# A change to a kernel

A Trainium2 kernel in raw Bass. Each change is traced through the code before it is run; then its result is given, and at the end why.

## The inputs

From the reference program:

~~~python
D_MODEL = 2048
BATCH = 1
SEQ = 512
DEPTH = 2
D_MIX = D_MODEL
N_GROUPS = 4
GROUP_W = D_MIX // N_GROUPS
ROPE_THETA = 500000.0
NORM_EPS = 1e-6
Q_BLOCK = 128
RW_HEAD = 64
RW_HEADS = GROUP_W // RW_HEAD
RW_DECAY_LORA = 32
RW_A_LORA = 32
RW_V_LORA = 32
RW_GN_EPS = 64e-5
RW_COLS = 3 * GROUP_W + RW_DECAY_LORA + RW_A_LORA
ML_HEADS = 4
ML_HEAD = GROUP_W // ML_HEADS
ML_CONV = 4
ML_CHUNK = 64
ML_COLS = 4 * GROUP_W + 2 * ML_HEADS
MLA_HEADS = 4
MLA_V = GROUP_W // MLA_HEADS
MLA_NOPE = 128
MLA_ROPE = 64
MLA_QK = MLA_NOPE + MLA_ROPE
MLA_Q_LORA = 384
MLA_KV_LORA = 256
MLA_COLS = MLA_Q_LORA + MLA_KV_LORA + MLA_ROPE
DA_HEADS = 4
DA_V = GROUP_W // DA_HEADS
DA_QK = DA_V // 2
DA_ROT = DA_QK // 4
DA_COLS = 3 * GROUP_W
IN_WIDTHS = (D_MIX, RW_COLS, ML_COLS, MLA_COLS, DA_COLS)
N_IN = sum(IN_WIDTHS)
kernel_name = 'hybrid_rwkv7_mlstm_mla_diffattn_parallel_heads'
~~~

The reference program's inputs, by name, type and shape:

~~~text
x: float32 [1, 512, 2048]
norm_g: float32 [2, 2048]
w_in: float32 [2, 2048, 7944]
w_out: float32 [2, 2048, 2048]
branch_beta: float32 [2, 4]
rw_mu: float32 [2, 1600]
rw_w0: float32 [2, 512]
rw_w_up: float32 [2, 32, 512]
rw_a0: float32 [2, 512]
rw_a_up: float32 [2, 32, 512]
rw_v0: float32 [1, 512]
rw_v_dn: float32 [1, 512, 32]
rw_v_up: float32 [1, 32, 512]
rw_k_k: float32 [2, 512]
rw_k_a: float32 [2, 512]
rw_r_k: float32 [2, 8, 64]
rw_ln_w: float32 [2, 512]
rw_ln_b: float32 [2, 512]
ml_conv_w: float32 [2, 4, 1024]
ml_conv_b: float32 [2, 1024]
ml_i_b: float32 [2, 4]
ml_f_b: float32 [2, 4]
ml_norm_g: float32 [2, 512]
mla_q_norm_g: float32 [2, 384]
mla_kv_norm_g: float32 [2, 256]
mla_w_q_b: float32 [2, 384, 768]
mla_w_kv_b: float32 [2, 256, 1024]
mla_q_g: float32 [2, 192]
mla_k_g: float32 [2, 192]
da_q_g: float32 [2, 64]
da_k_g: float32 [2, 64]
da_lq1: float32 [2, 64]
da_lk1: float32 [2, 64]
da_lq2: float32 [2, 64]
da_lk2: float32 [2, 64]
da_sub_g: float32 [2, 128]
~~~

## The kernel

This version passes the check below. Parts that the changes do not touch are left out, as marked.

~~~python
from contextlib import ExitStack
import math
import numpy as np
import concourse.bass as bass
from concourse import mybir
BF16 = mybir.dt.bfloat16
F32 = mybir.dt.float32
F32R = mybir.dt.float32r
ALU = mybir.AluOpType
ACT = mybir.ActivationFunctionType
AX = mybir.AxisListType.X
P = 128
D, T, DEPTH = 2048, 512, 2
NT = T // P
KT = D // P
G = 512
EPS = 1e-6
GN_EPS = 64e-5
HEADS = 4
RW_CHUNK = 64
NCH = T // RW_CHUNK
LEVELS = (2, 4, 8, 16, 32)
MASKED = -1e30
Z0 = 0
RW0 = D
RW_COLS = 3 * G + 64
# ... lines 27 to 29 left out
N_IN = DA0 + 3 * G
LANE = 32
PIECES = (
# ... lines 33 to 44 left out
NG = len(PIECES)
TOKEN_MAJOR = (G_MLV, G_DAV)
KV1, KPE_LORA, GATES = (4 * G_MISC + j for j in range(3))
STEPS = NG * KT
EARLY_K = 12
OUT_PARTS = ((0, EARLY_K), (EARLY_K, KT))
OUT = [(4 * q + c, c, k, k == k0, k == k1 - 1) for q, (k0, k1) in enumerate(OUT_PARTS) for c in range(4) for k in range(k0, k1)]
TAIL = 4 * (len(OUT_PARTS) - 1)
TAIL_K = KT - EARLY_K
EARLY = sum(q < TAIL for q, *_ in OUT)
ALL_STEPS = STEPS + len(OUT)
HI_FIRST, HI_LAST = 2 * KT, STEPS + EARLY + 4
N_RAW, N_SPLIT = 6, 4
SPLIT_AHEAD = STEPS + EARLY + 2
LOADED_AHEAD = SPLIT_AHEAD + N_RAW
Y_LOADS = STEPS - KT + 3 + N_RAW + N_SPLIT
def tiles_of(g):
    return 3 if g == G_MISC else 4
ROWS_OF_MEAN = (slice(0, 3), slice(3, 4))
PROJ_TILES = [(n, m) for n in range(STEPS) for m in range(tiles_of(n // KT))]
OUT_TILES = [(n, m) for n in range(STEPS, STEPS + EARLY) for m in range(4)]
FILL = dict(
# ... lines 67 to 83 left out
N_PAR = _at
CONST = {}
_at = 0
for _name, _n in (("ident", P), ("ones", P), ("bones", P), ("eps", 2),
                  ("mask_b", P), ("mask_k", P), ("levels", 5 * 64), ("level1", 64), ("reset", T),
                  ("eye64", 64),
                  ("neg", P), ("rot_mla", 64), ("cos_mla", T), ("sin_mla", T),
                  ("cos_da", T), ("sin_da", T),
                  ("causal", P), ("sel_u", 4 * P), ("sel_f", 4 * P), ("sel_u4", 4)):
    CONST[_name] = (_at, _n)
    _at += _n
N_CONST = _at
ALWAYS = CONST["mask_b"][0]
RW_CONST = (ALWAYS, CONST["neg"][0])
LA_CONST = (CONST["rot_mla"][0], CONST["cos_da"][0])
DA_CONST = (CONST["cos_da"][0], CONST["causal"][0])
ML_CONST = (CONST["causal"][0], N_CONST)
SWAPPED = np.concatenate([np.arange(8, 16), np.arange(0, 8), np.arange(16, 64)])
def constants():
    c = np.zeros((P, N_CONST), np.float32)
    def put(name, a):
        c[:a.shape[0], CONST[name][0]:CONST[name][0] + a.shape[1]] = a
    r, q = np.arange(P)[:, None], np.arange(P)[None, :]
    put("ident", np.eye(P))
    put("ones", np.ones((P, P)))
    same = r // 64 == q // 64
    put("bones", same * 1.0)
    put("eps", np.tile(np.array([[EPS, GN_EPS]]), (P, 1)))
# ... lines 112 to 118 left out
    put("reset", np.tile((np.arange(T) % RW_CHUNK != 0) * 1.0, (P, 1)))
# ... lines 120 to 122 left out
    def tables(rot):
        inv = theta ** (-np.arange(0, rot, 2, dtype=np.float32) / np.float32(rot))
        ang = np.arange(T, dtype=np.float32)[:, None] * inv[None, :]
        return np.cos(ang).T.astype(np.float32), np.sin(ang).T.astype(np.float32)
# ... lines 127 to 129 left out
    def rotation(n, half, block):
        m = np.zeros((n, n), np.float32)
        for b in range(0, n, block):
            for j in range(half):
                m[b + half + j, b + j] = -1.0
                m[b + j, b + half + j] = 1.0
        return m
    put("rot_mla", np.concatenate([rotation(64, 32, 64)] * 2))
    cs, sn = tables(16)
    cd, sd = np.ones((P, T), np.float32), np.zeros((P, T), np.float32)
    for b in (0, 64):
        cd[b:b + 16], sd[b:b + 16] = np.concatenate([cs, cs]), np.concatenate([-sn, sn])
    put("cos_da", cd)
    put("sin_da", sd)
    put("causal", (r <= q) * 1.0)
    su, sf, s4 = np.zeros((36, 4 * P)), np.zeros((100, 4 * P)), np.zeros((36, 4))
    for h in range(HEADS):
        su[h, h * P:(h + 1) * P], su[32 + h, h * P:(h + 1) * P] = 1.0, -1.0
        sf[64 + h, h * P:(h + 1) * P] = 1.0
        s4[h, h], s4[32 + h, h] = 1.0, -1.0
    put("sel_u", su)
    put("sel_f", sf)
    put("sel_u4", s4)
    return c
def parameters(given):
    table = np.zeros((P, DEPTH, N_PAR + 4), np.float32)
    def put(name, layer, values, at=0):
        first = COLS[name]
        table[at:at + values.shape[1], layer, first:first + values.shape[0]] = values.T
    for layer in range(DEPTH):
        for name in ("rw_w0", "rw_a0", "rw_k_k", "rw_k_a", "rw_ln_w", "rw_ln_b", "rw_r_k", "ml_conv_w", "ml_conv_b",
                     "ml_norm_g", "mla_q_norm_g", "mla_kv_norm_g", "da_sub_g", "norm_g"):
            put(name, layer, given[name][layer].reshape(-1, P))
        put("rw_v0", layer, given["rw_v0"][0].reshape(-1, P))
        put("rw_mu", layer, given["rw_mu"][layer, :3 * G].reshape(-1, P))
        table[0:64, layer, COLS["rw_mu"] + 12] = given["rw_mu"][layer, 3 * G:]
        for name in ("mla_q_g", "mla_k_g"):
            table[:, layer, COLS[name]] = given[name][layer, :P]
            for at in (0, 64):
                table[at:at + 64, layer, COLS[name] + 1] = given[name][layer, P:]
        for name in ("da_q_g", "da_k_g"):
            for half in range(2):
                put(name, layer, given[name][layer:layer + 1], 64 * half)
                put(name + "_swapped", layer, given[name][layer:layer + 1, SWAPPED], 64 * half)
        for at, name in ((0, "ml_i_b"), (32, "ml_f_b")):
            put("gate_bias", layer, given[name][layer:layer + 1], at)
        for j, name in enumerate(("da_lq1", "da_lk1", "da_lq2", "da_lk2")):
            table[0:64, layer, COLS["lambdas"] + j] = given[name][layer]
        table[:, layer, N_PAR:] = given["branch_beta"][layer]
    return table
def planned():
    left, plan = PROJ_TILES + OUT_TILES, {}
    def place(name, h=0, j=0, through=None):
        if through is None:
            n = FILL[name][h] if isinstance(FILL[name], tuple) else FILL[name]
        else:
            n = sum(step < (through + 1) * KT for step, _ in left)
        plan[name, h, j] = left[:n]
        del left[:n]
        assert name[:3] == "da_" or all(step < STEPS for step, _ in plan[name, h, j]), name
# ... lines 190 to 242 left out
PLAN = planned()
def tiles_before(g):
    return 4 * g - (g > G_MISC)
def out_end(q):
    return STEPS + sum(r <= q for r, *_ in OUT)
def z_tile(tile):
    return 4 * (G_Z_RW, G_Z_ML, G_Z_LA, G_Z_DA)[tile // 4] + tile % 4
def build(nc, a, out):
    with ExitStack() as ctx:
        def sb(name, shape, dt=F32):
            return ctx.enter_context(nc.sbuf_tensor(name, shape, dt))
        def sem(name):
            return ctx.enter_context(nc.semaphore(name))
# ... lines 256 to 268 left out
        ARENA = 24528
        arena = sb("arena", [P, ARENA])
        def carve(at, *shape):
            n = int(np.prod(shape))
            assert at + n <= ARENA, (at, n)
            v = arena[:, at:at + n]
            if len(shape) == 2:
                v = v.rearrange("p (a b) -> p a b", a=shape[0])
            if len(shape) == 3:
                v = v.rearrange("p (a b c) -> p a b c", a=shape[0], b=shape[1])
            return v
        class Region:
            def __init__(self, at=0):
                self.at = at
            def __call__(self, *shape):
                v = carve(self.at, *shape)
                self.at += int(np.prod(shape))
                return v
        def const(name, region=None, first=0):
            at, n = CONST[name]
            return (always if region is None else region)[:, at - first:at - first + n]
        ps_proj = ctx.enter_context(nc.psum_tensor("ps_proj", [P, 4, 512], F32))
        ps = ctx.enter_context(nc.psum_tensor("ps", [P, 4, 512], F32))
        p_dram = nc.dram_tensor("projected", (4 * NG, P, T), F32, kind="Internal").ap()
        y_hi_dram = nc.dram_tensor("gated_hi", (EARLY_K, P, T), F32, kind="Internal").ap()
        y_lo_dram = nc.dram_tensor("gated_lo", (EARLY_K, P, T), F32, kind="Internal").ap()
        x_dram = out[0].rearrange("(i p) d -> p i d", p=P)
        ident, ones, bones = const("ident"), const("ones"), const("bones")
        eps_col, gn_eps_col = const("eps")[:, 0:1], const("eps")[:, 1:2]
        x_tok = carve(ARENA - NT * D, NT, D)
        def col(name, j=0):
            return par[:, COLS[name] + j:COLS[name] + j + 1]
        beta = par[:, N_PAR:N_PAR + 4]
# ... lines 302 to 316 left out
        rg = Region()
# ... lines 318 to 352 left out
        rg = Region()
# ... lines 354 to 376 left out
        rg = Region()
# ... lines 378 to 395 left out
        assert rg.at <= ARENA - NT * D, rg.at
        rg = Region()
        above_rw = Region(ml_early)
        ml_const = above_rw(ML_CONST[1] - ML_CONST[0])
        ml_lanes = above_rw(2, T)
        ml_gt, ml_sg = ml_lanes[:, 0, :], ml_lanes[:, 1, :]
        ml_in = rg(2, T + 3)
        ml_acc = rg(2, T)
        ml_sil = rg(2, T)
        ml_v = rg(NT, G)
        ml_ucol = rg(NT, 4)
        ml_m, ml_nf = rg(T), rg(T)
        ml_w = rg(NT, T)
        ml_s = rg(NT, T)
        ml_h, ml_den, ml_sq = rg(T), rg(T), rg(T)
        ml_o, ml_oe, ml_rs = rg(T), rg(T), rg(T)
        ml_z, ml_yo, ml_e = rg(T), rg(T), rg(T)
        assert rg.at <= ml_early, rg.at
        causal = const("causal", ml_const, ML_CONST[0])
        sel_u, sel_f = const("sel_u", ml_const, ML_CONST[0]), const("sel_f", ml_const, ML_CONST[0])
        sel_u4 = const("sel_u4", ml_const, ML_CONST[0])
        carry = ones[:, 0:1].to_broadcast([P, T])
        s_setup, s_masks_ready = sem("setup_loaded"), sem("masks_ready")
        s_params_loaded = sem("params_loaded")
        s_x_loaded = [sem(f"x_loaded_{i}") for i in range(NT)]
        s_hi_split = sem("hi_split")
# ... lines 422 to 513 left out
        s_ml_gate_cleared = sem("ml_gate_cleared")
        s_ml_gate_loaded = sem("ml_gate_loaded")
        s_ml_cleared = sem("ml_cleared")
        s_ml_ucol_mm = sem("ml_ucol_mm")
# ... lines 518 to 521 left out
        s_ml_conv = sem("ml_conv")
        s_ml_conv_tanh = sem("ml_conv_tanh")
        s_ml_qk_ready = sem("ml_qk_ready")
        s_ml_gate_abs = sem("ml_gate_abs")
        s_ml_gate_log = sem("ml_gate_log")
        s_ml_gates = sem("ml_gates")
        s_ml_u_mm = sem("ml_u_mm")
        s_ml_max = sem("ml_max")
        s_ml_w_exp = sem("ml_w_exp")
        s_ml_scores_mm = sem("ml_scores_mm")
        s_ml_s_ready = sem("ml_s_ready")
        s_ml_num_mm = sem("ml_num_mm")
        s_ml_h_sq = sem("ml_h_sq")
# ... lines 535 to 558 left out
        def steps_of_weights():
            for g, pieces in enumerate(PIECES):
                for k in range(KT):
                    yield "w_in", k, pieces
            for _, c, k, *_ in OUT:
                yield "w_out", k, [(c * G, G)]
# ... lines 565 to 570 left out
        for layer in range(DEPTH + 1):
# ... lines 572 to 579 left out
            with nc.Block() as block:
# ... lines 581 to 628 left out
                def _(pe):
# ... lines 630 to 659 left out
                    def out_product(n, i, bank):
                        _, _, k, first, last_k = OUT[n - STEPS]
                        w1, w2 = w_hi[:, n % N_SPLIT, :], w_lo[:, n % N_SPLIT, :]
                        y1, y2 = h_hi[:, k, i * P:(i + 1) * P], h_lo[:, k, i * P:(i + 1) * P]
                        for j, (lhsT, rhs) in enumerate(((y1, w1), (y1, w2), (y2, w1))):
                            last = mm(bank[:, i, :], lhsT, rhs, start=(first and j == 0),
                                      stop=(last_k and j == 2))
                        if i == 3:
                            last.then_inc(s_split_used, 1)
                        elif last_k:
                            last.then_inc(s_out_done, 1)
                    def out_early(n, i):
                        q, c, k, first, _ = OUT[n - STEPS]
                        if i == 0:
                            pe.wait_ge(s_raw_split, base + n + 1)
                            if c == 0:
                                pe.wait_ge(s_y_loaded[k // 3], 32)
                        if first:
                            if q:
                                pe.wait_ge(s_out_added, tail * 16 + 4 * (q - 1) + i + 1)
                            elif i == 0:
                                pe.wait_ge(s_proj_copied, tiles_before(NG))
                        out_product(n, i, ps_proj)
                    def fill(name, h=0, j=0):
                        for n, m in PLAN[name, h, j]:
                            (project if n < STEPS else out_early)(n, m)
# ... lines 686 to 747 left out
                    def turn_probs(n, probs, pt, v, h, name):
                        for j in range(NT):
                            for i in range(j, NT):
                                last = turn(ps[:, j, i * P:(i + 1) * P], probs[:, i, j * P:(j + 1) * P], ident)
                        last.then_inc(s_probs_turned, 1)
                        fill(name, h)
                        pe.wait_ge(s_probs_t_copied, NT * (n + 1))
                        for j in range(NT):
                            last = mm(ps[:, 0, j * P:T], v[:, j, h * P:(h + 1) * P], pt[:, j, j * P:T],
                                      start=(j == 0), stop=(j == NT - 1))
                        last.then_inc(s_pv_done, 1)
# ... lines 759 to 971 left out
                        if hp == 0:
                            fill("to_z_rw")
                        fill("rw_gate", hp)
                    fill("to_mlo")
                    fill("ml_first")
                    pe.wait_ge(s_y_ready, 8)
                    pe.wait_ge(s_ml_gate_loaded, 16 * 4)
                    for i in range(NT):
                        last = mm(ps[:, 3, 4 * i:4 * i + 4], ml_gt[0:36, i * P:(i + 1) * P], sel_u4[0:36, :],
                                  start=True, stop=True)
                    last.then_inc(s_ml_ucol_mm, 1)
                    pe.wait_ge(s_ml_ucol_ready, 1)
                    for h in range(HEADS):
                        if h:
                            pe.wait_ge(s_y_ready, 8 + h)
                        mm(ps[:, 0, :], sel_u[0:36, h * P:(h + 1) * P], ml_gt[0:36, :], start=True, stop=True)
                        mm(ps[:, 1, :], sel_f[64:100, h * P:(h + 1) * P], ml_gt[64:100, :], start=True, stop=True
                           ).then_inc(s_ml_u_mm, 1)
                        fill("ml_qk", h)
                        pe.wait_ge(s_ml_max, h + 1)
                        pe.wait_ge(s_ml_qk_ready, h + 1)
                        for i in range(NT):
                            last = mm(ps[:, i, i * P:T], ml_acc[:, 1, i * P:(i + 1) * P], ml_acc[:, 0, i * P:T],
                                      start=True, stop=True)
                        last.then_inc(s_ml_scores_mm, 1)
# ... lines 997 to 1054 left out
                def _(act):
                    counts = [0]
                    def link(ins):
                        counts[0] += 1
                        ins.then_inc(s_act_order, 1)
                        act.wait_ge(s_act_order, counts[0])
# ... lines 1061 to 1074 left out
                    def high_part(at_all):
                        act.wait_ge(s_raw_loaded[at_all % N_RAW], raw_target[at_all])
                        if at_all >= N_SPLIT:
                            act.wait_ge(s_split_used, at_all - N_SPLIT + 1)
                        width = widths[at_all]
                        nc.scalar.activation(w_hi[:, at_all % N_SPLIT, 0:width], raw[:, at_all % N_RAW, 0:width], ACT.Copy
                                             ).then_inc(s_hi_by_act, 1)
                    def fill(name, h=0, j=0):
                        for n, m in PLAN[name, h, j]:
                            if n < STEPS and n % KT == KT - 1:
                                evacuate(n // KT, m)
                            if m == tiles_of(n // KT if n < STEPS else 0) - 1 and n + N_SPLIT < HI_FIRST:
                                high_part(base + n + N_SPLIT)
                    def wait_stored(g):
                        for m in range(4):
                            act.wait_ge(s_stored[m], 16 * (g + 1 - (m == 3 and g >= G_MISC)))
                    def load_z(tile, z):
                        act.dma_start(z, p_dram[z_tile(tile)]).then_inc(s_z_loaded, 16)
                    def tanh_z(n, z, e):
                        act.wait_ge(s_z_loaded, 16 * (n + 1))
                        if n % 4 and n < EARLY_K:
                            act.wait_ge(s_y_kept, 32 * n)
                        nc.scalar.activation(e, z, ACT.Tanh, scale=0.5).then_inc(s_z_tanh, 1)
                    def keep_y(n, tile, yo, z, e):
                        act.wait_ge(s_y_ready, n + 1)
                        if n % 4 < 3:
                            load_z(tile + 1, z)
                        act.wait_ge(s_y_halves, n + 1)
                        act.dma_start(y_hi_dram[tile], e).then_inc(s_y_kept, 16)
                        act.dma_start(y_lo_dram[tile], yo).then_inc(s_y_kept, 16)
                    def rstd(dst, src, n, eps):
                        link(nc.scalar.activation(dst, src, ACT.Ln, scale=1.0 / n, bias=eps))
                        return nc.scalar.activation(dst, dst, ACT.Exp, scale=-0.5)
                    if not tail:
                        act.dma_start(always[:], a["const"][:, 0:ALWAYS]).then_inc(s_setup, 16)
                        act.dma_start(neg_f32, a["const"][:, CONST["neg"][0]:CONST["neg"][0] + P]).then_inc(s_setup, 16)
                        act.dma_start(par_all[:], a["params"]).then_inc(s_params_loaded, 16)
                    squares = [0]
                    def square_x(i, c, n):
                        squares[0] += 1
                        nc.scalar.activation(x_junk[:, 0:n], x_tok[:, i, c * n:(c + 1) * n], ACT.Square,
                                             accum_out=ms_parts[:, i, c:c + 1]).then_inc(s_x_squared, 1)
                        act.wait_ge(s_x_squared, squares[0])
                    def root_of_mean(n, tiles):
                        act.wait_ge(s_x_squares, n + 1)
                        nc.scalar.activation(rs_x[:, tiles], ms[:, tiles], ACT.Sqrt, scale=1.0 / D, bias=EPS).then_inc(s_x_mean, 1)
                    def copy_mean(n, tiles):
                        cols = slice(tiles.start * P, tiles.stop * P)
                        act.wait_ge(s_rs_mm, n + 1)
                        nc.scalar.activation(rs_b[:, cols], ps_proj[:, n, cols], ACT.Copy).then_inc(s_rs_ready, 1)
                    def keep_x(c, tiles=slice(0, NT)):
                        act.wait_ge(s_out_added, 4 * c + tiles.stop)
                        act.dma_start(x_dram[:, tiles, c * G:(c + 1) * G], x_tok[:, tiles, c * G:(c + 1) * G]
                                      ).then_inc(s_out_kept, 16)
# ... lines 1129 to 1166 left out
                    for k in range(KT):
# ... lines 1168 to 1173 left out
                        if k > 3:
                            fill("begin", 0, k)
                    act.dma_start(la_const, a["const"][:, LA_CONST[0]:LA_CONST[1]]).then_inc(s_la_loaded, 16)
                    for k in range(3):
                        by_head = a["mla_w_q_b"][layer, k * P:(k + 1) * P, :].rearrange("p (h c) -> p h c", h=HEADS)
                        act.dma_start(la_wq[:, k, :].rearrange("p (h c) -> p h c", h=HEADS), by_head[:, :, 0:P]).then_inc(s_la_loaded, 16)
                        act.dma_start(la_wq_pe[:, k, :].rearrange("p (h c) -> p h c", h=HEADS), by_head[:, :, P:192]).then_inc(s_la_loaded, 16)
                    act.dma_start(la_wkv, a["mla_w_kv_b"][layer].rearrange("(k p) n -> p k n", p=P)).then_inc(s_la_loaded, 16)
                    fill("to_misc")
# ... lines 1183 to 1190 left out
                    link(nc.scalar.activation(la_rs[:, 1, :], ps[:, 1, :], ACT.Ln, scale=1.0 / 256, bias=EPS))
                    nc.scalar.activation(la_rs, la_rs, ACT.Exp, scale=-0.5).then_inc(s_la_rs_ready, 1)
                    act.wait_ge(s_da_lam_mm, 1)
                    nc.scalar.activation(lam2, ps[:, 3, 0:2], ACT.Exp).then_inc(s_da_lam_exp, 1)
                    fill("la_sums")
                    if tail:
# ... lines 1197 to 1201 left out
                    def copy_turned(n, pt, name):
                        act.wait_ge(s_probs_turned, n + 1)
                        for j in range(NT):
                            nc.scalar.activation(pt[:, j, j * P:T], ps[:, j, j * P:T], ACT.Copy).then_inc(s_probs_t_copied, 1)
                        fill(name, n % HEADS)
                    for h in range(HEADS):
# ... lines 1208 to 1219 left out
                        link(nc.scalar.activation(la_rq, ps[:, 3, 0:NT], ACT.Ln, scale=1.0 / 192, bias=EPS))
                        nc.scalar.activation(la_rskq, la_rskq, ACT.Exp, scale=-0.5).then_inc(s_la_rs_ready, 1)
                        fill("la_qk", h)
                        act.wait_ge(s_row_max, h + 1)
                        for i in range(NT):
                            nc.scalar.activation(la_p[:, i, 0:(i + 1) * P], ps[:, i, 0:(i + 1) * P], ACT.Exp, scale=la_rq[:, i:i + 1], bias=la_mx[:, i:i + 1], accum_out=la_sum[:, i:i + 1]).then_inc(s_probs_exp, 1)
                        fill("la_probs", h)
                        if h:
# ... lines 1228 to 1236 left out
                    act.wait_ge(s_y_kept, 32 * 4)
                    act.dma_start(rw_const, a["const"][:, RW_CONST[0]:RW_CONST[1]]).then_inc(s_rw_first_loaded, 16)
                    act.dma_start(rw_wup[0:32, :], a["rw_w_up"][layer]).then_inc(s_rw_first_loaded, 16)
                    act.dma_start(rw_wup[32:64, :], a["rw_a_up"][layer]).then_inc(s_rw_first_loaded, 16)
                    if mixes_v:
                        act.dma_start(rw_vup[64:96, :], a["rw_v_up"][layer - 1]).then_inc(s_rw_first_loaded, 16)
                        act.dma_start(rw_vdn, a["rw_v_dn"][layer - 1].rearrange("(k p) r -> p k r", p=P)).then_inc(s_rw_first_loaded, 16)
                    act.dma_start(ml_const, a["const"][:, ML_CONST[0]:ML_CONST[1]]).then_inc(s_ml_gate_loaded, 16)
                    act.wait_ge(s_ml_gate_cleared, 1)
                    by_lane = p_dram[GATES, 0:2 * LANE].rearrange("(j r) t -> r j t", j=2)
                    act.dma_start(ml_lanes[0:4], by_lane[0:4]).then_inc(s_ml_gate_loaded, 16)
                    act.dma_start(ml_lanes[32:36], by_lane[4:8]).then_inc(s_ml_gate_loaded, 16)
                    fill("to_v")
                    wait_stored(G_V)
# ... lines 1251 to 1253 left out
                    act.wait_ge(s_ml_gate_abs, 1)
                    link(nc.scalar.activation(ml_sg[32:36, :], ml_sg[32:36, :], ACT.Exp, scale=-1.0))
                    nc.scalar.activation(ml_sg[32:36, :], ml_sg[32:36, :], ACT.Ln, bias=1.0).then_inc(s_ml_gate_log, 1)
                    act.wait_ge(s_rw_shifted, 1)
                    nc.scalar.activation(rw_lora[0:32, 1:T + 1], rw_lora[0:32, 1:T + 1], ACT.Tanh).then_inc(s_rw_lora_tanh, 1)
                    fill("to_k")
                    wait_stored(G_K)
                    act.dma_start(rw_in[:, 0, 1:T + 1], p_dram[4 * G_R]).then_inc(s_rw_rk_loaded, 16)
                    act.dma_start(rw_in[:, 1, 1:T + 1], p_dram[4 * G_K]).then_inc(s_rw_rk_loaded, 16)
                    act.wait_ge(s_ml_gates, 1)
                    act.dma_start(ml_gt[64:68, :], ml_gt[32:36, :]).then_inc(s_ml_gate_loaded, 16)
                    fill("rw_first")
                    for hp in range(4):
                        act.wait_ge(s_rw_lora_mm, hp + 1)
                        link(nc.scalar.activation(rw_t[:, 0, :], ps[:, 0, :], ACT.Tanh, scale=0.5, bias=half_w0[:, hp:hp + 1]))
                        ins = nc.scalar.activation(rw_t[:, 1, :], ps[:, 1, :], ACT.Tanh, scale=0.5, bias=half_a0[:, hp:hp + 1])
                        if mixes_v:
# ... lines 1271 to 1278 left out
                        link(nc.scalar.activation(rw_wm, rw_cm, ACT.Exp))
                        nc.scalar.activation(rw_wi, rw_c, ACT.Exp, scale=-1.0).then_inc(s_rw_decay_exp, 1)
                        act.wait_ge(s_rw_kk_sum, hp + 1)
                        nc.scalar.activation(rw_nr, ps[:, 3, :], ACT.Sqrt).then_inc(s_rw_kk_root, 1)
# ... lines 1283 to 1340 left out
                    wait_stored(G_MLO)
                    act.wait_ge(s_ml_cleared, 1)
                    act.dma_start(ml_v, p_dram[4 * G_MLV:4 * G_MLV + 4].rearrange("j p t -> p j t")).then_inc(s_ml_first_loaded, 16)
                    def load_ml_qk(h):
                        act.dma_start(ml_in[:, 0, 3:T + 3], p_dram[4 * G_MLQ + h]).then_inc(s_ml_qk_loaded, 16)
                        act.dma_start(ml_in[:, 1, 3:T + 3], p_dram[4 * G_MLK + h]).then_inc(s_ml_qk_loaded, 16)
                    def load_ml_o(h):
                        act.dma_start(ml_o, p_dram[4 * G_MLO + h]).then_inc(s_ml_o_loaded, 16)
                    load_ml_qk(0)
                    load_ml_o(0)
                    for h in range(HEADS):
                        if h == 0:
                            fill("ml_first")
                        act.wait_ge(s_ml_conv, h + 1)
                        if h < HEADS - 1:
                            load_ml_qk(h + 1)
                        nc.scalar.activation(ml_sil, ml_acc, ACT.Tanh, scale=0.5).then_inc(s_ml_conv_tanh, 1)
                        act.wait_ge(s_ml_o_loaded, 16 * (h + 1))
                        nc.scalar.activation(ml_oe, ml_o, ACT.Tanh, scale=0.5).then_inc(s_ml_o_tanh, 1)
                        if h < HEADS - 1:
                            act.wait_ge(s_ml_o_tanh, h + 1)
                            load_ml_o(h + 1)
                        if h:
                            tanh_z(8 + h, ml_z, ml_e)
                        fill("ml_qk", h)
                        act.wait_ge(s_ml_max, h + 1)
                        link(nc.scalar.activation(ml_nf, ml_nf, ACT.Exp))
                        for i in range(NT):
                            nc.scalar.activation(ml_w[:, i, i * P:T], ml_w[:, i, i * P:T], ACT.Exp, scale=-1.0).then_inc(s_ml_w_exp, 1)
                        fill("ml_s", h)
                        if h == 0:
                            fill("to_z_ml")
                            wait_stored(G_Z_ML)
# ... lines 1374 to 1381 left out
                    def load_da_qk(h):
                        act.dma_start(da_in[:, 0, :], p_dram[4 * G_DAQ + h]).then_inc(s_da_loaded, 16)
                        act.dma_start(da_in[:, 1, :], p_dram[4 * G_DAK + h]).then_inc(s_da_loaded, 16)
                    def load_da_swapped(h):
                        for b in (0, 64):
                            for to, of in ((b, b + 8), (b + 8, b)):
                                act.dma_start(da_sw[to:to + 8], p_dram[4 * G_DAQ + h:4 * G_DAK + h + 1:4, of:of + 8].rearrange("s p t -> p s t")
                                              ).then_inc(s_da_swapped, 16)
                    def square_qk(h):
                        act.wait_ge(s_da_loaded, 32 * (h + 1))
                        link(nc.scalar.activation(da_sq, da_in, ACT.Square))
                        link(nc.scalar.activation(da_g[:, 0, :], da_in[:, 0, :], ACT.Copy, scale=col("da_q_g")))
                        nc.scalar.activation(da_g[:, 1, :], da_in[:, 1, :], ACT.Copy, scale=col("da_k_g")).then_inc(s_da_squared, 1)
                        if h < HEADS - 1:
                            act.wait_ge(s_da_squared, h + 1)
                            load_da_qk(h + 1)
                    fill("to_dak")
                    wait_stored(G_DAK)
                    load_da_qk(0)
                    act.dma_start(da_const, a["const"][:, DA_CONST[0]:DA_CONST[1]]).then_inc(s_da_first_loaded, 16)
                    act.dma_start(x_tok, x_dram if tail else a["x"][0].rearrange("(i p) d -> p i d", p=P)
                                  ).then_inc(s_x_prefetched, 16)
# ... lines 1404 to 1410 left out
                    for h in range(HEADS):
                        act.wait_ge(s_da_sums, h + 1)
                        link(nc.scalar.activation(da_rsk, ps[:, 1, :], ACT.Ln, scale=1.0 / 64, bias=EPS))
                        link(nc.scalar.activation(da_rq, ps[:, 0, 0:2 * NT], ACT.Ln, scale=1.0 / 64, bias=EPS))
                        nc.scalar.activation(da_rskq, da_rskq, ACT.Exp, scale=-0.5).then_inc(s_da_rs_ready, 1)
                        if h == 0:
                            fill("da_sums", h)
                        for half in range(2):
# ... lines 1419 to 1423 left out
                            for b in range(4):
                                i = 2 * half + b // 2
                                nc.scalar.activation(da_p[:, b, 0:(i + 1) * P], ps[:, b, 0:(i + 1) * P], ACT.Exp, scale=da_rq[:, 4 * half + b:4 * half + b + 1], bias=da_mx[:, b:b + 1], accum_out=da_sum[:, b:b + 1]).then_inc(s_da_probs_exp, 1)
                        if h == 0:
                            fill("da_half", h)
# ... lines 1429 to 1431 left out
                        if h < HEADS - 1:
                            square_qk(h + 1)
                        act.wait_ge(s_pv_done, HEADS + h + 1)
                        nc.scalar.activation(da_osq, ps[:, 0, :], ACT.Square).then_inc(s_da_osq_ready, 1)
                        act.wait_ge(s_da_osum_mm, h + 1)
# ... lines 1437 to 1441 left out
                def _(dve):
                    counts = [0]
                    v = nc.vector
                    def link(ins):
                        counts[0] += 1
                        ins.then_inc(s_dve_order, 1)
                        dve.wait_ge(s_dve_order, counts[0])
                    MUL, ADD, SUB, MAX, MIN = ALU.mult, ALU.add, ALU.subtract, ALU.max, ALU.min
                    def gate(n, j, z, e, yo, y):
# ... lines 1451 to 1459 left out
                        if n < EARLY_K:
                            link(v.tensor_copy(e.bitcast(F32R), yo))
                            v.tensor_tensor(yo.bitcast(F32R), yo, e, SUB).then_inc(s_y_halves, 1)
                    def add_tile(q, i, bank):
                        if i < 3:
                            dve.wait_ge(s_out_done, (3 * (q - TAIL) if q >= TAIL else 12 * tail + 3 * q) + i + 1)
                        else:
                            dve.wait_ge(s_split_used, (tail_base if q >= TAIL else base) + out_end(q))
                        part = x_tok[:, i, (q % 4) * G:(q % 4 + 1) * G]
                        v.tensor_tensor(part, part, bank[:, i, :], ADD).then_inc(s_out_added, 1)
# ... lines 1470 to 1486 left out
                    def inverse_root(n, tiles):
                        n_tiles = tiles.stop - tiles.start
                        dve.wait_ge(s_x_squared, 12 + tiles.stop if tail else 2 * tiles.stop)
                        v.tensor_reduce(ms[:, tiles], ms_parts[:, tiles, 0:pieces_of_x], AX, ADD).then_inc(s_x_squares, 1)
                        dve.wait_ge(s_x_mean, n + 1)
                        link(v.reciprocal(rs_x[:, tiles], rs_x[:, tiles]))
                        v.tensor_tensor(rs_diag[:, tiles, :], ident[:, None, :].to_broadcast([P, n_tiles, P]), rs_x[:, tiles, None].to_broadcast([P, n_tiles, P]), MUL).then_inc(s_rs_diag, 1)
# ... lines 1494 to 1505 left out
                    def scale_h(k):
                        dve.wait_ge(s_x_turned, k + 1)
                        if k >= 4:
                            dve.wait_ge(s_h_split, k - 3)
                        v.scalar_tensor_tensor(out=h_whole[:, k % 4, :], in0=ps[:, k % 4, :], scalar=col("norm_g", k), in1=rs_b, op0=MUL, op1=MUL).then_inc(s_h_scaled, 1)
                    dve.wait_ge(s_rs_ready, 2)
                    scale_h(0)
                    for k in range(KT):
                        if k + 1 < KT:
                            scale_h(k + 1)
                        dve.wait_ge(s_h_hi_ready, k + 1)
                        v.tensor_tensor(h_lo[:, k, :], h_whole[:, k % 4, :], h_hi[:, k, :].bitcast(F32), SUB).then_inc(s_h_split, 1)
                    dve.wait_ge(s_la_loaded, 16 * 12)
                    link(v.tensor_tensor(la_sq, la_in, la_in, MUL))
# ... lines 1520 to 1531 left out
                    def row_maxima(mx, banks, scales):
                        for b, i in banks:
                            link(v.tensor_reduce(mx[:, b:b + 1], ps[:, b, 0:(i + 1) * P], AX, MAX))
                        return v.scalar_tensor_tensor(out=mx, in0=mx, scalar=-1.0, in1=scales, op0=MUL, op1=MUL)
# ... lines 1536 to 1564 left out
                    def shift(x, mu, rows_=slice(0, P)):
                        link(v.tensor_tensor(rw_d[rows_, :], x[rows_, 0:T], x[rows_, 1:T + 1], SUB))
                        return v.scalar_tensor_tensor(out=x[rows_, 1:T + 1], in0=rw_d[rows_, :],
                                                      scalar=mu[rows_, :], in1=x[rows_, 1:T + 1], op0=MUL, op1=ADD)
# ... lines 1569 to 1572 left out
                    link(v.memset(rw_v[:, :, 0:1], 0.0))
                    gates, forget = slice(0, 36), slice(32, 36)
                    dve.wait_ge(s_ml_gate_cleared, 1)
                    dve.wait_ge(s_ml_gate_loaded, 16 * 3)
                    link(v.scalar_tensor_tensor(out=ml_gt[gates, :], in0=ml_lanes[gates, 1, :], scalar=gate_bias[gates, :], in1=ml_gt[gates, :], op0=ADD, op1=ADD))
                    v.scalar_tensor_tensor(out=ml_sg[forget, :], in0=ml_gt[forget, :], scalar=-1.0, in1=ml_gt[forget, :], op0=MUL, op1=MAX).then_inc(s_ml_gate_abs, 1)
                    dve.wait_ge(s_ml_gate_log, 1)
                    link(v.scalar_tensor_tensor(out=ml_sg[forget, :], in0=ml_gt[forget, :], scalar=0.0, in1=ml_sg[forget, :], op0=MIN, op1=SUB))
                    v.tensor_tensor_scan(ml_gt[forget, :], carry[forget, :], ml_sg[forget, :], 0.0, MUL, ADD).then_inc(s_ml_gates, 1)
                    dve.wait_ge(s_rw_first_loaded, 16 * rw_loads)
                    shift(rw_lora, col("rw_mu", 12), slice(0, 64)).then_inc(s_rw_shifted, 1)
                    dve.wait_ge(s_rw_shifted, 1)
                    for j in range(4):
                        ins = shift(rw_v[:, j, :], col("rw_mu", 8 + j))
                        if j < 3:
# ... lines 1588 to 1592 left out
                    for hp in range(4):
# ... lines 1594 to 1603 left out
                        link(v.tensor_tensor_scan(rw_c, reset, decay, 0.0, MUL, ADD))
                        v.tensor_tensor(rw_cm, rw_c, decay, SUB).then_inc(s_rw_decay, 1)
                        dve.wait_ge(s_rw_decay, hp + 1)
                        if mixes_v:
# ... lines 1608 to 1634 left out
                        for f, (dst, mask) in enumerate(((rw_gb, mask_b), (rw_gk, mask_k))):
# ... lines 1636 to 1642 left out
                            if f == 0:
                                link(v.tensor_tensor(rw_xt, rw_gb[:, :, 0:64], level1[:, None, :].to_broadcast([P, 8, 64]), MUL))
                                v.tensor_tensor(rw_xt, eye64[:, None, :].to_broadcast([P, 8, 64]), rw_xt, SUB).then_inc(s_rw_xt_first, 1)
                        n_levels = len(LEVELS)
                        for lv in range(n_levels):
# ... lines 1648 to 1651 left out
                            if lv < n_levels - 1:
                                dve.wait_ge(s_rw_x_mm, (n_levels - 1) * hp + lv + 1)
                                x = rw_x.rearrange("p (h i) c -> p h (i c)", h=2)
                                v.tensor_tensor(x, x, ps[:, 0:2, 256:512], SUB).then_inc(s_rw_x_stepped, 1)
                        dve.wait_ge(s_rw_xt_mm, n_levels * (hp + 1))
                        xt = rw_xt.rearrange("p (h i) c -> p h (i c)", h=2)
                        v.tensor_tensor(xt, xt, ps[:, 2:4, 0:256], SUB).then_inc(s_rw_xt_stepped, 1)
                        dve.wait_ge(s_rw_pu_mm, hp + 1)
                        v.tensor_copy(rw_pu[:, 4:8, :], ps[:, 1, :].rearrange("p (i c) -> p i c", i=NT)).then_inc(s_rw_pu_ready, 1)
# ... lines 1661 to 1698 left out
                    def convolve(h):
                        dve.wait_ge(s_ml_qk_loaded, 32 * (h + 1))
                        for s, n in ((0, h), (1, 4 + h)):
                            link(v.tensor_scalar(ml_acc[:, s, :], ml_in[:, s, 3:T + 3], col("ml_conv_w", 24 + n), col("ml_conv_b", n), MUL, ADD))
                            for tap in (2, 1, 0):
                                ins = v.scalar_tensor_tensor(out=ml_acc[:, s, :], in0=ml_in[:, s, tap:tap + T], scalar=col("ml_conv_w", 8 * tap + n), in1=ml_acc[:, s, :], op0=MUL, op1=ADD)
                                if s and not tap:
                                    ins.then_inc(s_ml_conv, 1)
                                else:
                                    link(ins)
                    convolve(0)
                    for h in range(HEADS):
                        dve.wait_ge(s_ml_u_mm, h + 1)
                        link(v.tensor_tensor_scan(ml_m, carry, ps[:, 0, :], 0.0, MUL, MAX))
                        link(v.scalar_tensor_tensor(out=ml_nf, in0=ps[:, 1, :], scalar=-1.0, in1=ml_m, op0=MUL, op1=SUB))
                        for i in range(NT):
                            ins = v.tensor_scalar(ml_w[:, i, i * P:T], ml_m[:, i * P:T], ml_ucol[:, i, h:h + 1], 0.0, SUB, MAX)
                            if i == NT - 1:
                                ins.then_inc(s_ml_max, 1)
                            else:
                                link(ins)
# ... lines 1720 to 1723 left out
                        for i in range(NT):
                            link(v.scalar_tensor_tensor(out=ml_s[:, i, i * P:T], in0=ps[:, i, i * P:T], scalar=0.25 * float(P) ** -0.5, in1=ml_w[:, i, i * P:T], op0=MUL, op1=MUL))
                            ins = v.tensor_tensor(ml_s[:, i, i * P:(i + 1) * P], ml_s[:, i, i * P:(i + 1) * P], causal, MUL)
                            if i == NT - 1:
                                ins.then_inc(s_ml_s_ready, 1)
# ... lines 1729 to 1743 left out
                    def split_y(k, y):
                        link(v.tensor_copy(h_hi[:, k, :], y))
                        v.tensor_tensor(h_lo[:, k, :], y, h_hi[:, k, :].bitcast(F32), SUB).then_inc(s_y_split, 1)
                    def fill(name, h=0, j=0):
                        for n, i in PLAN[name, h, j]:
                            if n >= STEPS:
                                q, _, _, _, last_k = OUT[n - STEPS]
                                if last_k:
                                    if q == 0 and i == 0:
                                        dve.wait_ge(s_x_prefetched, 16)
                                    add_tile(q, i, ps_proj)
# ... lines 1755 to 1798 left out
_INS = ["x", "w_in", "w_out", "rw_w_up", "rw_a_up", "rw_v_dn", "rw_v_up", "mla_w_q_b", "mla_w_kv_b"]
_OUT = ((1, T, D), "float32")
def kernel(**inputs):
# ... lines 1802 to 1808 left out
    for name, a in given.items():
        arrays[f"in_{name}_dram"] = a
        args[name] = nc.dram_tensor(f"in_{name}_dram", a.shape, mybir.dt.from_np(a.dtype), kind="ExternalInput").ap()
    out = nc.dram_tensor("out_0_dram", _OUT[0], mybir.dt.from_np(np.dtype(_OUT[1])), kind="ExternalOutput").ap()
# ... lines 1813 to 1816 left out
~~~

## The check

Each version is built for the chip and then run in the instruction-level simulator with its race detector on. The run must end, and the outputs must be finite and agree with the reference within bounds. A version can fail by a data race, a semaphore race, a deadlock, NaN or inf, wrong values, a read of memory that it has not written, or a refusal by the build. The simulator fills memory that was never written with NaN and refuses most reads of bytes that still belong to an earlier tile. The race detector takes semaphore waits and drains, with what follows from them, as order. Queue order serves between TensorE's matmuls and transposes, except in the row-tile case below; on another engine it does not order a compute instruction's write after an earlier compute instruction's read, whatever the distance. It also counts as data races, when nothing orders them, two engines on one PSUM bank and 32-partition quadrant, reads included; two matmuls from different row tiles of one tiling mode into one bank and quadrant; and two Pool instructions in which different Q7 cores both read or both write the same 16 partitions, the cores being counted from each operand's start partition. A wait on an engine's compute instruction covers its earlier compute instructions. Most reads of SBUF or PSUM bytes last written under another tensor's name are refused, padding included.

## Change 1, to the kernel above

~~~diff
--- before.py
+++ after.py
@@ -89,7 +89,7 @@
                   ("eye64", 64),
                   ("neg", P), ("rot_mla", 64), ("cos_mla", T), ("sin_mla", T),
                   ("cos_da", T), ("sin_da", T),
-                  ("causal", P), ("sel_u", 4 * P), ("sel_f", 4 * P), ("sel_u4", 4)):
+                  ("causal", P), ("sel_u4", 4)):
     CONST[_name] = (_at, _n)
     _at += _n
 N_CONST = _at
@@ -142,13 +142,9 @@
     put("cos_da", cd)
     put("sin_da", sd)
     put("causal", (r <= q) * 1.0)
-    su, sf, s4 = np.zeros((36, 4 * P)), np.zeros((100, 4 * P)), np.zeros((36, 4))
+    s4 = np.zeros((36, 4))
     for h in range(HEADS):
-        su[h, h * P:(h + 1) * P], su[32 + h, h * P:(h + 1) * P] = 1.0, -1.0
-        sf[64 + h, h * P:(h + 1) * P] = 1.0
         s4[h, h], s4[32 + h, h] = 1.0, -1.0
-    put("sel_u", su)
-    put("sel_f", sf)
     put("sel_u4", s4)
     return c
 def parameters(given):
@@ -292,6 +288,7 @@
         p_dram = nc.dram_tensor("projected", (4 * NG, P, T), F32, kind="Internal").ap()
         y_hi_dram = nc.dram_tensor("gated_hi", (EARLY_K, P, T), F32, kind="Internal").ap()
         y_lo_dram = nc.dram_tensor("gated_lo", (EARLY_K, P, T), F32, kind="Internal").ap()
+        rows_dram = nc.dram_tensor("gate_rows", (HEADS, 2, T), F32, kind="Internal").ap()
         x_dram = out[0].rearrange("(i p) d -> p i d", p=P)
         ident, ones, bones = const("ident"), const("ones"), const("bones")
         eps_col, gn_eps_col = const("eps")[:, 0:1], const("eps")[:, 1:2]
@@ -399,12 +396,13 @@
         ml_const = above_rw(ML_CONST[1] - ML_CONST[0])
         ml_lanes = above_rw(2, T)
         ml_gt, ml_sg = ml_lanes[:, 0, :], ml_lanes[:, 1, :]
+        ml_rows = above_rw(2, T)
         ml_in = rg(2, T + 3)
         ml_acc = rg(2, T)
         ml_sil = rg(2, T)
         ml_v = rg(NT, G)
         ml_ucol = rg(NT, 4)
-        ml_m, ml_nf = rg(T), rg(T)
+        ml_mn = rg(2, 2, T)
         ml_w = rg(NT, T)
         ml_s = rg(NT, T)
         ml_h, ml_den, ml_sq = rg(T), rg(T), rg(T)
@@ -412,7 +410,6 @@
         ml_z, ml_yo, ml_e = rg(T), rg(T), rg(T)
         assert rg.at <= ml_early, rg.at
         causal = const("causal", ml_const, ML_CONST[0])
-        sel_u, sel_f = const("sel_u", ml_const, ML_CONST[0]), const("sel_f", ml_const, ML_CONST[0])
         sel_u4 = const("sel_u4", ml_const, ML_CONST[0])
         carry = ones[:, 0:1].to_broadcast([P, T])
         s_setup, s_masks_ready = sem("setup_loaded"), sem("masks_ready")
@@ -525,7 +522,8 @@
         s_ml_gate_abs = sem("ml_gate_abs")
         s_ml_gate_log = sem("ml_gate_log")
         s_ml_gates = sem("ml_gates")
-        s_ml_u_mm = sem("ml_u_mm")
+        s_ml_rows_stored = sem("ml_rows_stored")
+        s_ml_rows_loaded = sem("ml_rows_loaded")
         s_ml_max = sem("ml_max")
         s_ml_w_exp = sem("ml_w_exp")
         s_ml_scores_mm = sem("ml_scores_mm")
@@ -975,19 +973,17 @@
                     fill("to_mlo")
                     fill("ml_first")
                     pe.wait_ge(s_y_ready, 8)
-                    pe.wait_ge(s_ml_gate_loaded, 16 * 4)
+                    pe.wait_ge(s_ml_gate_loaded, 16 * 3)
+                    pe.wait_ge(s_ml_gates, 1)
                     for i in range(NT):
                         last = mm(ps[:, 3, 4 * i:4 * i + 4], ml_gt[0:36, i * P:(i + 1) * P], sel_u4[0:36, :],
                                   start=True, stop=True)
                     last.then_inc(s_ml_ucol_mm, 1)
                     pe.wait_ge(s_ml_ucol_ready, 1)
                     for h in range(HEADS):
+                        fill("ml_qk", h)
                         if h:
                             pe.wait_ge(s_y_ready, 8 + h)
-                        mm(ps[:, 0, :], sel_u[0:36, h * P:(h + 1) * P], ml_gt[0:36, :], start=True, stop=True)
-                        mm(ps[:, 1, :], sel_f[64:100, h * P:(h + 1) * P], ml_gt[64:100, :], start=True, stop=True
-                           ).then_inc(s_ml_u_mm, 1)
-                        fill("ml_qk", h)
                         pe.wait_ge(s_ml_max, h + 1)
                         pe.wait_ge(s_ml_qk_ready, h + 1)
                         for i in range(NT):
@@ -1261,7 +1257,8 @@
                     act.dma_start(rw_in[:, 0, 1:T + 1], p_dram[4 * G_R]).then_inc(s_rw_rk_loaded, 16)
                     act.dma_start(rw_in[:, 1, 1:T + 1], p_dram[4 * G_K]).then_inc(s_rw_rk_loaded, 16)
                     act.wait_ge(s_ml_gates, 1)
-                    act.dma_start(ml_gt[64:68, :], ml_gt[32:36, :]).then_inc(s_ml_gate_loaded, 16)
+                    link(nc.scalar.activation(ml_rows[0:HEADS, 1, :], ml_rows[0:HEADS, 1, :], ACT.Exp))
+                    act.dma_start(rows_dram, ml_rows[0:HEADS]).then_inc(s_ml_rows_stored, 16)
                     fill("rw_first")
                     for hp in range(4):
                         act.wait_ge(s_rw_lora_mm, hp + 1)
@@ -1344,9 +1341,13 @@
                     def load_ml_qk(h):
                         act.dma_start(ml_in[:, 0, 3:T + 3], p_dram[4 * G_MLQ + h]).then_inc(s_ml_qk_loaded, 16)
                         act.dma_start(ml_in[:, 1, 3:T + 3], p_dram[4 * G_MLK + h]).then_inc(s_ml_qk_loaded, 16)
+                    def load_ml_rows(h):
+                        act.dma_start(ml_mn[:, h % 2], rows_dram[h].partition_broadcast(P)).then_inc(s_ml_rows_loaded, 16)
                     def load_ml_o(h):
                         act.dma_start(ml_o, p_dram[4 * G_MLO + h]).then_inc(s_ml_o_loaded, 16)
                     load_ml_qk(0)
+                    act.wait_ge(s_ml_rows_stored, 16)
+                    load_ml_rows(0)
                     load_ml_o(0)
                     for h in range(HEADS):
                         if h == 0:
@@ -1354,6 +1355,7 @@
                         act.wait_ge(s_ml_conv, h + 1)
                         if h < HEADS - 1:
                             load_ml_qk(h + 1)
+                            load_ml_rows(h + 1)
                         nc.scalar.activation(ml_sil, ml_acc, ACT.Tanh, scale=0.5).then_inc(s_ml_conv_tanh, 1)
                         act.wait_ge(s_ml_o_loaded, 16 * (h + 1))
                         nc.scalar.activation(ml_oe, ml_o, ACT.Tanh, scale=0.5).then_inc(s_ml_o_tanh, 1)
@@ -1364,7 +1366,6 @@
                             tanh_z(8 + h, ml_z, ml_e)
                         fill("ml_qk", h)
                         act.wait_ge(s_ml_max, h + 1)
-                        link(nc.scalar.activation(ml_nf, ml_nf, ACT.Exp))
                         for i in range(NT):
                             nc.scalar.activation(ml_w[:, i, i * P:T], ml_w[:, i, i * P:T], ACT.Exp, scale=-1.0).then_inc(s_ml_w_exp, 1)
                         fill("ml_s", h)
@@ -1578,7 +1579,12 @@
                     v.scalar_tensor_tensor(out=ml_sg[forget, :], in0=ml_gt[forget, :], scalar=-1.0, in1=ml_gt[forget, :], op0=MUL, op1=MAX).then_inc(s_ml_gate_abs, 1)
                     dve.wait_ge(s_ml_gate_log, 1)
                     link(v.scalar_tensor_tensor(out=ml_sg[forget, :], in0=ml_gt[forget, :], scalar=0.0, in1=ml_sg[forget, :], op0=MIN, op1=SUB))
-                    v.tensor_tensor_scan(ml_gt[forget, :], carry[forget, :], ml_sg[forget, :], 0.0, MUL, ADD).then_inc(s_ml_gates, 1)
+                    link(v.tensor_tensor_scan(ml_gt[forget, :], carry[forget, :], ml_sg[forget, :], 0.0, MUL, ADD))
+                    heads = slice(0, HEADS)
+                    link(v.tensor_copy(ml_sg[heads, :], ml_gt[forget, :]))
+                    link(v.tensor_tensor(ml_rows[heads, 1, :], ml_gt[heads, :], ml_sg[heads, :], SUB))
+                    link(v.tensor_tensor_scan(ml_rows[heads, 0, :], carry[heads, :], ml_rows[heads, 1, :], 0.0, MUL, MAX))
+                    v.scalar_tensor_tensor(out=ml_rows[heads, 1, :], in0=ml_sg[heads, :], scalar=-1.0, in1=ml_rows[heads, 0, :], op0=MUL, op1=SUB).then_inc(s_ml_gates, 1)
                     dve.wait_ge(s_rw_first_loaded, 16 * rw_loads)
                     shift(rw_lora, col("rw_mu", 12), slice(0, 64)).then_inc(s_rw_shifted, 1)
                     dve.wait_ge(s_rw_shifted, 1)
@@ -1708,9 +1714,8 @@
                                     link(ins)
                     convolve(0)
                     for h in range(HEADS):
-                        dve.wait_ge(s_ml_u_mm, h + 1)
-                        link(v.tensor_tensor_scan(ml_m, carry, ps[:, 0, :], 0.0, MUL, MAX))
-                        link(v.scalar_tensor_tensor(out=ml_nf, in0=ps[:, 1, :], scalar=-1.0, in1=ml_m, op0=MUL, op1=SUB))
+                        ml_m, ml_nf = ml_mn[:, h % 2, 0, :], ml_mn[:, h % 2, 1, :]
+                        dve.wait_ge(s_ml_rows_loaded, 16 * (h + 1))
                         for i in range(NT):
                             ins = v.tensor_scalar(ml_w[:, i, i * P:T], ml_m[:, i * P:T], ml_ucol[:, i, h:h + 1], 0.0, SUB, MAX)
                             if i == NT - 1:
~~~

### Trace

1. The hunks in order.
- `CONST` loses `sel_u` and `sel_f` (1024 columns), and `sel_u4` stays.
- `constants()` drops the arrays for them.
- `rows_dram` is new, shape (4, 2, 512).
- `ml_rows` (2×512) is new above `ml_lanes`. `ml_m, ml_nf` (2×512) become `ml_mn` (2×2×512, slot `h % 2`).
- `sel_u, sel_f` views are removed.
- `s_ml_u_mm` is removed; `s_ml_rows_stored` and `s_ml_rows_loaded` are added.
- PE: the gate wait drops from 64 to 48, a wait on `s_ml_gates` is added, two matmuls into banks 0 and 1 are removed, and `fill("ml_qk", h)` moves up.
- ACT: the copy to lanes 64:68 becomes an Exp on `ml_rows` and a store to `rows_dram`.
- ACT: `load_ml_rows` is added, called for head 0 before the loop and for head h+1 inside it. The per-head Exp of `ml_nf` goes.
- DVE: the rows are computed once on 4 partitions, and each head waits for `s_ml_rows_loaded` at `16 * (h + 1)`.

2. Space. Above the RW area, `ml_const` shrinks by 1024 columns and `ml_rows` adds 1024, so the end is unmoved. In the ML region the total is 1030+1024+1024+2048+16+2048+2048+2048+1536+1536+1536 = 15894 columns, 1024 more than before. `ml_early` is not printed, so `rg.at <= ml_early` cannot be formed.

3. The row arithmetic on DVE. `ml_gt[32:36]` receives the running sum F, now under `link`. `ml_sg[0:4]` gets F; its old contents (raw gate rows) were read by the earlier linked bias add. Row 1 becomes `ml_gt[0:4] - F` = u, row 0 the scan of max(m, u) from 0, and row 1 then -F - m in place. This is the formula that the removed DVE lines applied to PSUM. Each step waits for the preceding one through `link`, and the last increments `s_ml_gates`. The two-input instructions have both inputs starting in quadrant 0; only the one-input copy goes from partition 32 to 0. The mismatch that the Trainium skill's VectorE page warns of needs two SBUF inputs starting in different quadrants, so it does not arise. Row 1 is written before the scan reads it, so nothing unwritten is read.

4. Store side. ACT waits for `s_ml_gates` 1, runs Exp on `ml_rows[0:HEADS, 1, :]`, and `link` waits for that before `act.dma_start(rows_dram, ml_rows[0:HEADS])`. Shapes are [4, 2, 512] on both sides. `act.wait_ge(s_ml_rows_stored, 16)` precedes `load_ml_rows(0)`, and it is the only DMA on that semaphore in the layer. The DRAM read is therefore ordered after the DRAM write.

5. PE count. Increments on `s_ml_gate_loaded` are now `ml_const`, lanes 0:4 and lanes 32:36: 48, and `wait_ge(..., 16 * 3)` asks for the full total. F in lanes 32:36 used to be implied by the fourth DMA; `wait_ge(s_ml_gates, 1)` replaces that. The matmul reads lanes 0 to 35, all of which were already read by the old `sel_u4` matmul.

6. Removed waits. `s_ml_u_mm` had one waiter on DVE, now removed with the matmuls. For the scores, PE waits for `s_y_ready` 8+h, `s_ml_max` h+1 and `s_ml_qk_ready` h+1 before writing banks 0 to 3. None of those depends on the moved fill on PE, and the fill uses `ps_proj`. DVE reaches `s_ml_max` from the loaded rows and `ml_ucol`, so no cycle closes there.

7. Slot reuse. Does `load_ml_rows(h + 1)` overwrite a slot that head h-1 still reads? It targets slot (h+1) % 2. ACT issues it in iteration h, after iteration h-1, whose closing lines (1374 to 1381, partly the head's output work) are left out. If they hold that head's `keep_y`, then `s_y_ready` orders DVE's reads before it. This depends on lines not printed and is left there.

8. The loaded semaphore. What is known when the second broadcast is issued? ACT for head 0:
- `load_ml_qk(0)`: 32 due on `s_ml_qk_loaded`.
- `load_ml_rows(0)`: 16 due on `s_ml_rows_loaded`.
- `load_ml_o(0)`.
- `act.wait_ge(s_ml_conv, 1)`.
- `load_ml_qk(1)`, then `load_ml_rows(1)`: a further 16 due on `s_ml_rows_loaded`.

`s_ml_conv` reaches 1 at the end of `convolve(0)`, which waited only for `s_ml_qk_loaded` 32. DVE's `dve.wait_ge(s_ml_rows_loaded, 16 * (h + 1))` for head 0 comes after `convolve(0)`. So nothing that leads to the issue of `load_ml_rows(1)` has seen `load_ml_rows(0)` finish.

9. Could the queue supply that order? Both are issued from ACT. The Trainium skill's DMA page says completion is not FIFO per issuing engine, and that when two DMAs in flight share one semaphore a wait can pass before the earlier has landed, because the later one's increments fill the count. DVE's wait for 16 in head 0 can thus be met by, say, 10 increments of rows(0) and 6 of rows(1), while `ml_mn[:, 0]` is still partly stale.

10. Middle and last trips. At h = 1, `load_ml_rows(2)` follows `s_ml_conv` 2. By then ACT has passed `s_ml_max` 1, which shows that DVE's wait for 16 passed, but not that rows(1) is complete. That wait (32) stands at DVE's head 1, before `s_ml_max` 2, which ACT awaits only later in iteration 1. Unless an unseen line waits on this new semaphore, the same overlap repeats at h = 2 with rows(3). At h = 3 there is no load.

11. Comparison with neighbours. `load_ml_qk(h+1)` follows `s_ml_conv`, whose instruction waited for the full 32 of the preceding pair. `load_ml_o(h+1)` follows `s_ml_o_loaded` at `16 * (h + 1)`. Each of those has the earlier loads complete before reissue; `load_ml_rows` alone lacks it.

12. Weighing. The arithmetic, the store and PE's counts close. The slot reuse and `ml_early` rest on unseen lines. The fault that stands on printed lines is `s_ml_rows_loaded`: two DMAs can be in flight on it while DVE waits for the first's count. It exists on every schedule as a missing order, and it is met at head 0 of the first layer. A data race on `ml_mn` slot 0 is its consequence, but the ambiguous wait comes first. The forecast is a semaphore race.

Verdict before the run: it fails with a semaphore race (chance of passing: 8 in 100).

### Result

The version failed with a semaphore race.

~~~text
SemaphoreRace: Activation (I-9574) increments semaphore 223:ml_rows_loaded from 16 to 32 and is not ordered after DVE (I-10905)'s wait for it >= 16, which can be met by Activation (I-9569) (incremented it to 16) and also by this update: on hardware the wait may pass after either.
~~~

## Trying a fix

Step 8 found it: I-9569 is the DMA of `load_ml_rows(0)`, I-9574 that of `load_ml_rows(1)`, and I-10905 DVE's wait for 16 on `s_ml_rows_loaded`. A repair can order each later load after the earlier load's 16. One ACT wait before the reissue covers every head.

~~~diff
--- before.py
+++ after.py
@@ -1356,4 +1356,5 @@
                         if h < HEADS - 1:
                             load_ml_qk(h + 1)
+                            act.wait_ge(s_ml_rows_loaded, 16 * (h + 1))
                             load_ml_rows(h + 1)
                         nc.scalar.activation(ml_sil, ml_acc, ACT.Tanh, scale=0.5).then_inc(s_ml_conv_tanh, 1)
~~~

ACT now waits for 16, 32 and 48 before loads 1, 2 and 3, so each load's increments follow those that DVE's wait counts. No cycle can form, since each awaited DMA was issued earlier and needs nothing further. What remains is the reuse of an `ml_mn` slot, likely ordered by `keep_y` in left-out lines, and the unprinted size `ml_early`, which the build has accepted. A hidden second fault is possible but less likely than a pass. Chance of passing: 83 in 100.

The patched version passed the check.

The pass confirms that ordering each row load after the preceding one's full count clears the message; the patched version was not run on a chip. The patch cures the fault and keeps the row loads and both slots. It gives up two row loads in flight together, and ACT's `ml_sil` Tanh now stands behind the current load. The forecast's `keep_y` was a guess at left-out lines, marked as likely.

## Why change 1 failed

The deciding rule is in the message and on the Trainium skill's DMA page: a wait proves a load landed only if no other load can fill its count. Before the change these rows came from PE matmuls counted by `s_ml_u_mm`, one increment per head, each issued behind `s_y_ready`, so the per-head hand-over to DVE did not rest on a DMA count.

A chip could be harmed: if the increments mix, DVE reads `ml_mn[:, 0]` partly stale. No run shows this on a chip (not run).

The trace in hindsight. Steps 8 and 9 decided it, and both hold. Step 10's extension to h = 1 fits the printed lines, but it also depends on where DVE calls `convolve(1)`, which is not printed, and the message names only head 0.

One sentence of step 3 is too broad: the scan into `ml_gt[forget, :]`, now under `link`, has both inputs starting at partition 32, in quadrant 1 and not 0. They still share a quadrant, so the step's conclusion holds. The recount agrees: 15894 columns, 1024 more than before, and 48 on `s_ml_gate_loaded`.

Step 2 (`ml_early`) and step 7 (slot reuse) rested on left-out lines. The failing version's build had already settled the space. The patched version's pass answers the slot reuse as far as the check goes: the load kept its place, and the added wait says nothing of DVE's reads of head h-1, so the order against those reads comes from lines that the patch did not touch.

To carry over. When a change adds repeated DMA loads on one shared semaphore, check that whatever releases the next load follows either the consumer's wait for the present one or the present load's full count; a signal from work that precedes both gives no such order.
